# A change to a kernel

A Trainium2 kernel in Tile for eight cores. Each change is traced through the code before it is run; then its result is given, and at the end why.

## The inputs

From the reference program:

~~~python
D_MODEL = 2048
BATCH = 1
SEQ = 256
DEPTH = 1
CHUNK = 64
EPS = 1e-6
M_WIDTH = D_MODEL // 2
M_HEADS = 4
M_HEAD_DIM = M_WIDTH // M_HEADS
CONV_WIDTH = 4
S_WIDTH = D_MODEL // 4
S_GROUP = 16
S_GROUPS = S_WIDTH // S_GROUP
S_STATE = 64
STEP_MIN = 1e-3
STEP_MAX = 1e-1
N_BRANCH = 2
IN_COLS = 2 * M_WIDTH + S_WIDTH + N_BRANCH * D_MODEL
FFN_HIDDEN = ((-(-8 * D_MODEL // 3) + 255) // 256) * 256
kernel_name = 'hybrid_mlstm_s5_gated_block'
_first_inputs = setup_float32
_narrow_inputs = setup_float32
~~~

The reference program's inputs, by name, type and shape, before any split over the cores:

~~~text
x: bfloat16 [1, 256, 2048]
norm_mix_g: bfloat16 [1, 2048]
w_in: bfloat16 [1, 2048, 6656]
conv_w: bfloat16 [1, 4, 1024]
conv_b: bfloat16 [1, 1024]
w_q: bfloat16 [1, 4, 256, 256]
w_k: bfloat16 [1, 4, 256, 256]
w_v: bfloat16 [1, 4, 256, 256]
w_if: bfloat16 [1, 3072, 8]
b_if: bfloat16 [1, 8]
mh_norm_g: bfloat16 [1, 1024]
skip: bfloat16 [1, 1024]
w_up_m: bfloat16 [1, 1024, 2048]
s5_a_re: bfloat16 [1, 32, 64]
s5_a_im: bfloat16 [1, 32, 64]
s5_log_step: bfloat16 [1, 32]
s5_b_re: bfloat16 [1, 32, 64, 16]
s5_b_im: bfloat16 [1, 32, 64, 16]
s5_c_re: bfloat16 [1, 32, 16, 64]
s5_c_im: bfloat16 [1, 32, 16, 64]
s5_d: bfloat16 [1, 512]
w_glu: bfloat16 [1, 512, 512]
b_glu: bfloat16 [1, 512]
w_up_s: bfloat16 [1, 512, 2048]
b_gate: bfloat16 [1, 4096]
w_out: bfloat16 [1, 2048, 2048]
norm_ffn_g: bfloat16 [1, 2048]
w_ffn_gate: bfloat16 [1, 2048, 5632]
w_ffn_up: bfloat16 [1, 2048, 5632]
w_ffn_down: bfloat16 [1, 5632, 2048]
norm_final_g: bfloat16 [2048]
~~~

## The kernel

This version passes the check below. Parts that the changes do not touch are left out, as marked.

~~~python
import math
import numpy as np
import ml_dtypes
import concourse.bass as bass
from concourse import mybir
from concourse.libnrt import PhysicalAddress, logical_to_physical_core_id
from concourse.replica_groups import get_dma_mask_from_physical
BF = mybir.dt.bfloat16
F32 = mybir.dt.float32
AF = mybir.ActivationFunctionType
OP = mybir.AluOpType
ALL8 = ("core_a", "core_b", "hbm")
HEAD = ("core_a", "core_b")
EPS = 1e-6
MAGIC = 12582912.0
def input_shard_spec():
    return {
        "conv_w": (None, None, HEAD),
        "conv_b": (None, HEAD),
        "w_q": (None, HEAD, None, None),
        "w_k": (None, HEAD, None, None),
        "w_v": (None, HEAD, None, None),
# ... lines 23 to 64 left out
    pc = np.zeros((8, 128, 258))
# ... lines 66 to 73 left out
def kernel(tc, ins, outs):
    nc = tc.nc
    out = outs[0]
    V, S, G, T, SP = nc.vector, nc.scalar, nc.gpsimd, nc.tensor, nc.sync
# ... lines 78 to 81 left out
    pid = SP.partition_id()
    par = pid % 2
    hd = pid // 2
    SYNC = mybir.DependencyInfo(mybir.DependencyClass.Sync, mybir.DependencyReason.DATA)
# ... lines 86 to 92 left out
    ):
# ... lines 94 to 104 left out
        def sb(shape, dt, name):
            if name in places:
                p, o = places[name]
                return p.tile(shape, dt, name=name, tag=name, offset=o * 1024)
            return pool.tile(shape, dt, name=name)
        def tp(shape, dt, tag):
            return tmp.tile(shape, dt, name=tag, tag=tag)
        cnt = [0]
        def ps(shape, dt=F32):
            cnt[0] += 1
            return psp.tile(shape, dt, name="ps%d" % cnt[0], tag="b")
        def ld(out, in_, eng=None, after=None):
            d = (eng or SP).dma_start(out=out, in_=in_)
            if after is not None:
                tc.add_manual_dep(d.ins, after.ins.name, SYNC, reason="order of loads")
            return d
        with tc.manual_schedule():
# ... lines 122 to 136 left out
            pc = sb([128, 258], F32, "pc")
# ... lines 138 to 146 left out
            W = ins["w_in"][0].rearrange("(p k) c -> p k c", k=16)
            wx = sb([128, 16, 128], BF, "wx")
            wu = sb([128, 16, 64], BF, "wu")
            wop = sb([128, 16, 128], BF, "wop")
            wg = [sb([128, 16, 256], BF, "wg%d" % b) for b in range(2)]
            xT = sb([128, 16, 256], BF, "xT")
            for tt in range(2):
                for i in range(2):
                    ld(xs[:, tt, 1024 * i:1024 * i + 1024], xv[:, tt, 1024 * i:1024 * i + 1024])
            S.preload_act_table_set("natural_log_exp_and_others")
            ld(cb[:, 0:128], dcb[:, 0:128], S)
            ld(gmix[:], ins["norm_mix_g"][0].rearrange("(p k) -> p k", k=16), S)
# ... lines 159 to 163 left out
            for q in range(2):
                ld(ls[64 * q:64 * q + 64, :], lsv[q:q + 1, :].to_broadcast([64, 2]), G)
            for ri, nm in enumerate(("s5_b_re", "s5_b_im")):
                ld(sB[:, ri, :, :], ins[nm][0].rearrange("(j q) p c -> (q p) j c", j=2), G)
            for ri, nm in enumerate(("s5_c_re", "s5_c_im")):
                ld(sC[:, ri, :], ins[nm][0].rearrange("g c p -> (g c) p"), G)
            for i in range(2):
                ld(wx[:, 8 * i:8 * i + 8, :], W[:, 8 * i:8 * i + 8, bass.ds(pid * 128, 128)])
            ld(cf[:, 0:256], dcf[:, 0:256])
            ld(wu[:], W[:, :, bass.ds(2048 + pid * 64, 64)])
            ld(cb[:, 128:1024], dcb[:, 128:1024])
            wq = sb([128, 2, 256], BF, "wq")
# ... lines 176 to 180 left out
            wvv = ins["w_v"][0, 0].rearrange("(c p) e -> p c e", p=128)
            ld(wv[:, :, 0:128], wvv[:, :, bass.ds(par * 128, 128)])
            ld(wv[:, :, 128:256], wvv[:, :, bass.ds(128 - par * 128, 128)])
            WIF = ins["w_if"][0]
            ld(wif[:, 0:2, :], WIF[bass.ds(hd * 256, 256), :].rearrange("(c p) g -> p c g", p=128))
            ld(wif[:, 2:4, :], WIF[bass.ds(hd * 256 + 1024, 256), :].rearrange("(c p) g -> p c g", p=128))
            ld(wif[:, 4, :], WIF[bass.ds(pid * 128 + 2048, 128), :])
            ld(bifr[:], ins["b_if"][0].rearrange("(g o) -> g o", o=1))
            bgv = ins["b_gate"][0].rearrange("(b d) -> b d", b=2)
            for b in range(2):
                ld(prB[2 + 2 * b:4 + 2 * b, :], bgv[b, bass.ds(pid * 256, 256)].rearrange("(c p) -> c p", p=128))
            ld(wop[:], W[:, :, bass.ds(1024 + pid * 128, 128)])
            ld(prB[0:1, :], ins["mh_norm_g"][:, :])
            ld(prB[1:2, :], ins["skip"][:, :])
            ld(prB[6:8, :], ins["norm_ffn_g"][0].rearrange("(c p) -> c p", p=128))
            ld(prB[8:12, :], ins["b_glu"][0].rearrange("(c p) -> c p", p=128))
            ld(s5d[:], ins["s5_d"][0].rearrange("(p o) -> p o", o=1))
            ld(pc[:], dpc[bass.ds(pid, 1), :, :].rearrange("o p f -> (o p) f"))
            def load_gate(b, i, after=None):
                return ld(wg[b][:, 8 * i:8 * i + 8, :], W[:, 8 * i:8 * i + 8, bass.ds(2560 + b * 2048 + pid * 256, 256)], after=after)
            load_gate(1, 0)
            wglu = sb([128, 4, 512], BF, "wglu")
            wum = sb([128, 8, 256], BF, "wum")
            wus = sb([128, 4, 256], BF, "wus")
            xo = sb([128, 2, 256], BF, "xo")
            ident = cb[:, 0:128]
            negI = cb[:, 128:256]
# ... lines 208 to 216 left out
            with cc_cm as cc:
                sems = iter(cc.sems)
                def exch(dst, src, dst_tile, **kw):
                    sem = next(sems)
                    inc = cc.remote_dma_broadcast_einops(dst, src, remote_sem=sem, **kw)
                    cc.wait_inc(sem, inc, acquire=[dst_tile[:]])
                epst = sb([128, 1], F32, "epst")
                hpi = sb([128, 1], F32, "hpi")
                zero = sb([128, 1], F32, "zero")
                onec = sb([128, 1], F32, "onec")
                lne = sb([128, 1], F32, "lne")
                wz = sb([128, 512], BF, "wz")
                xm = sb([128, 2, 260], BF, "xm")
                V.memset(wz[:], 0.0)
                pair = (V.partition_id() // 2) * 2
                for t, v in ((epst, EPS), (hpi, math.pi / 2), (zero, 0.0), (onec, 1.0), (lne, math.log(EPS))):
                    V.memset(t[:], v)
                V.memset(xm[:, :, 0:4], 0.0)
                def warm(n):
                    pw_ = ps([128, 512])
                    for _ in range(n):
                        T.matmul(pw_[:, 0:256], lhsT=wz[:, 0:128], rhs=wz[:, 0:256], start=True, stop=True)
                warm(22)
                pcA = sb([128, 14], F32, "pcA")
                pcAb = sb([128, 8], BF, "pcAb")
# ... lines 242 to 262 left out
                def sumsq(eng, tt, slot, o, n):
                    jk = sb([128, 1024], BF, "jk%d" % jkn[0])
                    jkn[0] += 1
                    xa = xs[:, tt, o:o + n]
                    if eng is S:
                        S.activation(jk[:, 0:n], xa, AF.Square, accum_out=ss[:, tt, slot:slot + 1])
                    else:
                        V.scalar_tensor_tensor(out=jk[:, 0:n], in0=xa, scalar=1.0, in1=xa, op0=OP.mult, op1=OP.mult, accum_out=ss[:, tt, slot:slot + 1])
                def radd(tt):
                    V.tensor_reduce(out=sst[:, tt:tt + 1], in_=ss[:, tt, :], axis=mybir.AxisListType.X, op=OP.add)
                def rnorm(tt):
                    S.activation(r1[:, tt:tt + 1], sst[:, tt:tt + 1], AF.Ln, scale=1.0 / 2048, bias=epst[:])
                    S.activation(r1[:, tt:tt + 1], r1[:, tt:tt + 1], AF.Exp, scale=-0.5)
                def mkdg(tt):
                    V.tensor_scalar(out=dg[:, tt, :], in0=ident, scalar1=r1[:, tt:tt + 1], scalar2=None, op0=OP.mult)
                xsv = xs[:].rearrange("p tt (q k) -> p tt k q", k=16)
                ptb = {}
                def xpose(tt, b):
                    pt = ps([128, 4, 128])
                    for kk in range(4):
                        T.matmul(pt[:, kk, :], lhsT=xsv[:, tt, 4 * b + kk, :], rhs=dg[:, tt, :], start=True, stop=True)
                    ptb[tt, b] = pt
                def evac_dve(tt, b):
                    V.tensor_tensor(out=xT[:, 4 * b:4 * b + 4, tt * 128:tt * 128 + 128], in0=ptb[tt, b][:],
                                    in1=gmf[:, 4 * b:4 * b + 4].unsqueeze(2).to_broadcast([128, 4, 128]), op=OP.mult)
                def evac_act(tt, b):
                    for kk in range(4):
                        k = 4 * b + kk
                        S.activation(xT[:, k, tt * 128:tt * 128 + 128], ptb[tt, b][:, kk, :], AF.Copy, scale=gmf[:, k:k + 1])
                sumsq(S, 0, 0, 0, 1024)
                sumsq(S, 0, 1, 1024, 512)
# ... lines 294 to 298 left out
                sumsq(S, 1, 1, 512, 1024)
                S.activation(step[:], ls[:], AF.Exp)
                sumsq(V, 1, 2, 1536, 512)
                for b in range(4):
                    xpose(0, b)
                    if b == 1:
                        pA = ps([128, 14], BF)
                        T.transpose(pA[:, 0:10], prA[:], ident[0:10, 0:10])
                        T.transpose(pA[:, 10:14], prS[:], ident[0:4, 0:4])
                warm(2)
                V.tensor_copy(pcA[:], pA[:])
                radd(1)
# ... lines 311 to 320 left out
                G.tensor_tensor(out=turn[:], in0=aim, in1=step[:], op=OP.mult)
                G.tensor_scalar(out=turn[:], in0=turn[:], scalar1=1.0 / (2 * math.pi), scalar2=None, op0=OP.mult)
                G.tensor_tensor(out=ph[:], in0=iota.unsqueeze(1).to_broadcast([128, 2, 256]),
                                in1=turn[:].unsqueeze(2).to_broadcast([128, 2, 256]), op=OP.mult)
# ... lines 325 to 338 left out
                V.reciprocal(l2[:], l2[:])
                def proj(dst, w, c0, cn, ks=range(16)):
                    for k in ks:
                        T.matmul(dst, lhsT=w[:, k, c0:c0 + cn], rhs=xT[:, k, :], start=(k == 0), stop=(k == 15))
# ... lines 343 to 372 left out
                V.tensor_tensor(out=cfi[:], in0=cfi[:], in1=l2[:], op=OP.mult)
                cfrb = cfr[:].unsqueeze(2).to_broadcast([128, 2, 16])
                cfib = cfi[:].unsqueeze(2).to_broadcast([128, 2, 16])
                bb = sb([128, 2, 2, 16], F32, "bb")
                u1 = sb([128, 2, 2, 16], F32, "u1")
                for ri in range(2):
                    V.tensor_tensor(out=bb[:, :, ri, :], in0=sB[:, ri, :, :], in1=cfrb, op=OP.mult)
                    V.tensor_tensor(out=u1[:, :, ri, :], in0=sB[:, 1 - ri, :, :], in1=cfib, op=OP.mult)
                V.tensor_copy(xm[:, :, 4:260], rE[:, bass.ds(pair, 2), :])
                V.tensor_tensor(out=bb[:, :, 0, :], in0=bb[:, :, 0, :], in1=u1[:, :, 0, :], op=OP.subtract)
                V.tensor_tensor(out=bb[:, :, 1, :], in0=bb[:, :, 1, :], in1=u1[:, :, 1, :], op=OP.add)
                Z = sb([128, 2, 2, 64], BF, "Z")
                sC2 = sb([64, 2, 2, 64], BF, "sC2")
                G.tensor_copy(sC2[:], sC[:].unsqueeze(2).to_broadcast([64, 2, 2, 64]))
                pcg = sb([128, 256], BF, "pcg")
                G.tensor_copy(pcg[:], pc[:, 0:256])
                G.memset(rO[1][:], 0.0)
                for j in range(2):
                    V.tensor_tensor(out=Z[:, j, :, :].rearrange("p r (g c) -> p r g c", c=16),
                                    in0=bb[:, j, :, :].unsqueeze(2).to_broadcast([128, 2, 4, 16]),
                                    in1=maskc[:, 0, j, :].rearrange("p (g c) -> p g c", c=16).unsqueeze(1).to_broadcast([128, 2, 4, 16]),
                                    op=OP.mult)
                xmt = xm[:, :, 4:260]
                xc = sb([128, 2, 256], BF, "xc")
                for c in range(2):
                    pv = ps([128, 256])
                    for jj in range(4):
                        T.matmul(pv[:], lhsT=diag[:, 2 * jj + c, :], rhs=xm[:, c, 1 + jj:257 + jj], start=(jj == 0), stop=(jj == 3))
                    S.activation(xc[:, c, :], pv[:], AF.Silu, bias=pcA[:, 8 + c:9 + c])
                BT = sb([64, 2, 2, 128], BF, "BT")
                pz = ps([64, 2, 2, 128], BF)
# ... lines 404 to 407 left out
                CT = sb([128, 3, 2, 64], BF, "CT")
                pct = ps([128, 2, 64], BF)
                for ri in range(2):
                    T.transpose(pct[:, ri, :], sC2[:, ri, :, :].rearrange("p a b -> p (a b)"), ident[0:64, 0:64])
                V.tensor_tensor(out=CT[:, 0:2, :, :], in0=pct[:, 0, :].unsqueeze(1).unsqueeze(1).to_broadcast([128, 2, 2, 64]), in1=maskc, op=OP.mult)
                V.tensor_tensor(out=CT[:, 2, :, :], in0=pct[:, 1, :].unsqueeze(1).to_broadcast([128, 2, 64]), in1=maskc[:, 1, :, :], op=OP.mult)
                wifs = sb([128, 4, 8], BF, "wifs")
                V.tensor_scalar(out=wifs[:], in0=wif[:, 0:4, :], scalar1=0.5, scalar2=None, op0=OP.mult)
# ... lines 416 to 420 left out
                for w in (wq, wk):
                    pq = ps([128, 2, 256])
                    for e in range(2):
                        for c in range(2):
                            T.matmul(pq[:, e, :], lhsT=w[:, c, e * 128:e * 128 + 128], rhs=xc[:, c, :], start=(c == 0), stop=(c == 1))
                    pqk.append(pq)
                S.activation(qT[:], pqk[0][:], AF.Copy)
# ... lines 428 to 449 left out
                y2 = sb([128, 2, 2, 256], BF, "y2")
                csb = [cs[:, j, :].unsqueeze(1).to_broadcast([128, 2, 256]) for j in range(2)]
                snb = [sn[:, j, :].unsqueeze(1).to_broadcast([128, 2, 256]) for j in range(2)]
                V.tensor_tensor(out=y1[:, 0, :, :], in0=bu[:, 0, :, :], in1=csb[0], op=OP.mult)
                i_gp = V.tensor_scalar(out=gp[:], in0=pg[:], scalar1=bif8[:], scalar2=None, op0=OP.add)
                exch(rG[:].rearrange_multi_partition("(r g) t -> r g t", g=8), gp[:], rG, repeat="R g t -> S R g t")
                V.tensor_tensor(out=y2[:, 0, :, :], in0=bu[:, 0, :, :], in1=snb[0], op=OP.mult)
                load_gate(1, 1, after=i_gp)
                for i in range(2):
                    load_gate(0, i)
                ld(wus[:], ins["w_up_s"][0].rearrange("(r p) c -> p r c", p=128))
                ld(wglu[:], ins["w_glu"][0].rearrange("(r p) c -> p r c", p=128))
                ld(wum[:], ins["w_up_m"][0].rearrange("(r p) c -> p r c", p=128))
                ld(xo[:], xv[:, :, bass.ds(pid * 256, 256)])
                wout = sb([128, 8, 2, 256], BF, "wout")
                WO = ins["w_out"][0].rearrange("(r j p) c -> p r j c", j=2, p=128)
                ld(wout[:, :, 0, :], WO[:, :, 0, :])
                po = ps([128, 256])
                proj(po[:], wop, 0, 128, range(8))
                to = sb([128, 256], F32, "to")
                S.preload_act_table_set("natural_log_exp_and_others")
                gg = sb([128, 256], BF, "gg")
                S.activation(gg[0:64, :], rG[:], AF.Copy)
# ... lines 473 to 476 left out
                def zrot(j):
                    pr_ = ps([128, 2, 256])
                    T.matmul(pr_[:, 0, :], lhsT=ident, rhs=y1[:, j, 0, :], start=True, stop=False)
                    T.matmul(pr_[:, 0, :], lhsT=ident, rhs=y2[:, j, 1, :], start=False, stop=True)
                    T.matmul(pr_[:, 1, :], lhsT=ident, rhs=y1[:, j, 1, :], start=True, stop=False)
                    T.matmul(pr_[:, 1, :], lhsT=negI, rhs=y2[:, j, 0, :], start=False, stop=True)
                    pzr[j] = pr_
                zrot(0)
                zrot(1)
                pB = ps([128, 12], BF)
                T.transpose(pB[:], prB[:], ident[0:12, 0:12])
                pcB = sb([128, 12], F32, "pcB")
                pcH = sb([128, 12], F32, "pcH")
                S.activation(pcB[:], pB[:], AF.Copy)
                G.tensor_scalar(out=pcH[:], in0=pcB[:], scalar1=0.5, scalar2=None, op0=OP.mult)
                s5f = sb([64, 1], F32, "s5f")
                G.tensor_copy(s5f[:], s5d[:])
                sk = sb([128, 2], F32, "sk")
                skx = sb([128, 256], F32, "skx")
                sky = sb([128, 256], F32, "sky")
                qa = sb([128, 256], F32, "qa")
                pif = ps([128, 2, 256])
                for i in (1, 0):
                    T.matmul(pif[:, i, :], lhsT=pcg[:, 128 * i:128 * i + 128], rhs=gg[:], start=True, stop=True)
                proj(po[:], wop, 0, 128, range(8, 16))
                psc = ps([128, 384])
                for e in range(2):
# ... lines 504 to 511 left out
                def scan(j):
                    mb = mag[:, j:j + 1].to_broadcast([128, 256])
                    for ri in range(2):
                        V.tensor_tensor_scan(out=zz[:, j, ri, :], data0=mb, data1=pzr[j][:, ri, :], initial=0.0, op0=OP.mult, op1=OP.add)
                lf = sb([128, 256], F32, "lf")
                S.activation(lf[:], pif[:, 1, :], AF.Abs)
                S.activation(lf[:], lf[:], AF.Exp, scale=-1.0)
                S.activation(lf[:], lf[:], AF.Ln, bias=1.0)
                S.activation(vs[:], pvs[:], AF.Copy)
                scan(0)
                G.tensor_tensor(out=y1[:, 0, :, :], in0=zz[:, 0, :, :], in1=csb[0], op=OP.mult)
                G.tensor_tensor(out=y2[:, 0, :, :], in0=zz[:, 0, :, :], in1=snb[0], op=OP.mult)
                G.tensor_tensor(out=y1[:, 0, 0, :], in0=y1[:, 0, 0, :], in1=y2[:, 0, 1, :], op=OP.subtract)
                G.tensor_tensor(out=y2[:, 0, 0, :], in0=y2[:, 0, 0, :], in1=y1[:, 0, 1, :], op=OP.add)
                scan(1)
                V.tensor_tensor(out=y1[:, 1, :, :], in0=zz[:, 1, :, :], in1=csb[1], op=OP.mult)
                V.tensor_tensor(out=y2[:, 1, :, :], in0=zz[:, 1, :, :], in1=snb[1], op=OP.mult)
                pg1 = ps([128, 2, 256])
                proj(pg1[:, 0, :], wg[1], 0, 128)
                py = ps([64, 256])
                T.matmul(py[:], lhsT=CT[:, 0, 1, :], rhs=y1[:, 1, 0, :], start=True, stop=False)
                T.matmul(py[:], lhsT=CT[:, 1, 1, :], rhs=y2[:, 1, 1, :], start=False, stop=False)
                T.matmul(py[:], lhsT=CT[:, 2, 1, :], rhs=y2[:, 1, 0, :], start=False, stop=False)
                T.matmul(py[:], lhsT=CT[:, 2, 1, :], rhs=y1[:, 1, 1, :], start=False, stop=False)
                T.matmul(py[:], lhsT=CT[:, 0, 0, :], rhs=y1[:, 0, 0, :], start=False, stop=False)
                T.matmul(py[:], lhsT=CT[:, 2, 0, :], rhs=y2[:, 0, 0, :], start=False, stop=True)
                scm = sb([128, 384], F32, "scm")
                V.scalar_tensor_tensor(out=lf[:], in0=pif[:, 1, :], scalar=0.0, in1=lf[:], op0=OP.min, op1=OP.subtract)
                Fc = sb([128, 256], F32, "Fc")
                V.tensor_tensor_scan(out=Fc[:], data0=onec[:].to_broadcast([128, 256]), data1=lf[:], initial=0.0, op0=OP.mult, op1=OP.add)
                av = sb([128, 256], F32, "av")
                V.tensor_tensor(out=av[:], in0=pif[:, 0, :], in1=Fc[:], op=OP.subtract)
# ... lines 544 to 548 left out
                Mx = sb([128, 256], F32, "Mx")
                V.tensor_tensor_scan(out=Mx[:], data0=zero[:].to_broadcast([128, 256]), data1=av[:], initial=0.0, op0=OP.add, op1=OP.max)
                V.tensor_tensor(out=scm[:], in0=psc[:], in1=mask, op=OP.mult)
                dd0 = sb([128, 384], F32, "dd0")
                S.activation(dd0[:, 0:256], Mx[:], AF.Exp, scale=-1.0, bias=ac[:, 0:1])
                S.activation(dd0[:, 256:384], Mx[:, 128:256], AF.Exp, scale=-1.0, bias=ac[:, 1:2])
                e2 = sb([128, 256], F32, "e2")
                G.tensor_tensor(out=e2[:], in0=Fc[:], in1=Mx[:], op=OP.add)
                G.tensor_scalar(out=e2[:], in0=e2[:], scalar1=-27.0, scalar2=14.0, op0=OP.max, op1=OP.min)
                G.tensor_scalar(out=sk[:], in0=pc[:, 256:258], scalar1=pcB[:, 1:2], scalar2=None, op0=OP.mult)
                G.tensor_scalar(out=skx[:], in0=xc[:, 0, :], scalar1=sk[:, 0:1], scalar2=None, op0=OP.mult)
                G.tensor_scalar(out=sky[:], in0=xc[:, 1, :], scalar1=sk[:, 1:2], scalar2=None, op0=OP.mult)
                G.tensor_tensor(out=skx[:], in0=sky[:], in1=skx[:], op=OP.add)
                ys = sb([64, 256], F32, "ys")
                yw = sb([64, 256], F32, "yw")
                gs = sb([64, 256], BF, "gs")
                V.scalar_tensor_tensor(out=ys[:], in0=uT[:], scalar=s5f[:], in1=py[:], op0=OP.mult, op1=OP.add)
                S.activation(yw[:], ys[:], AF.Square, scale=math.sqrt(0.044715))
                S.activation(e2[:], e2[:], AF.Exp, scale=-2.0, bias=lne[:])
                sc = sb([128, 384], BF, "sc")
                V.scalar_tensor_tensor(out=sc[:], in0=dd0[:], scalar=1.0, in1=scm[:], op0=OP.min, op1=OP.mult)
                V.scalar_tensor_tensor(out=yw[:], in0=yw[:], scalar=1.0, in1=ys[:], op0=OP.add, op1=OP.mult)
                V.tensor_scalar(out=yw[:], in0=yw[:], scalar1=-26.0, scalar2=None, op0=OP.max)
                V.tensor_scalar(out=to[:], in0=po[:], scalar1=-40.0, scalar2=None, op0=OP.max)
                proj(pg1[:, 1, :], wg[1], 128, 128)
                pn = [ps([128, 256]) for _ in range(2)]
                pd = ps([128, 256])
                for dst, l0, l1 in ((pn[1], vs[:, 0, 128:256], vs[:, 1, 128:256]), (pn[0], vs[:, 0, 0:128], vs[:, 1, 0:128]), (pd, ones, ones)):
                    T.matmul(dst[:], lhsT=l0, rhs=sc[:, 0:256], start=True, stop=False)
                    T.matmul(dst[:, 128:256], lhsT=l1, rhs=sc[:, 256:384], start=False, stop=True)
                sq = sb([128, 2, 256], BF, "sq")
                zt = sb([128, 256], F32, "zt")
                S.activation(yw[:], yw[:], AF.Exp, scale=-1.5957691216)
                S.activation(sq[:, 1, :], pn[1][:], AF.Square)
                S.activation(sq[:, 0, :], pn[0][:], AF.Square)
                S.activation(zt[:], pd[:], AF.Square, scale=math.sqrt(EPS))
                V.tensor_tensor(out=zt[:], in0=zt[:], in1=e2[:], op=OP.max)
                pg0 = [ps([128, 256]) for _ in range(2)]
                proj(pg0[0][:], wg[0], 0, 128, range(4))
                pss = ps([128, 256])
                for e in (1, 0):
                    T.matmul(pss[:], lhsT=ones, rhs=sq[:, e, :], start=(e == 1), stop=(e == 0))
                V.scalar_tensor_tensor(out=zt[:], in0=pss[:], scalar=1.0 / 256, in1=zt[:], op0=OP.mult, op1=OP.add)
                S.activation(yw[:], yw[:], AF.Ln, bias=1.0)
                S.activation(to[:], to[:], AF.Exp, scale=-1.0)
                S.activation(yw[:], yw[:], AF.Exp, scale=-1.0)
                S.activation(to[:], to[:], AF.Ln, bias=1.0)
                S.activation(zt[:], zt[:], AF.Ln)
                S.activation(to[:], to[:], AF.Exp, scale=-1.0)
                S.activation(zt[:], zt[:], AF.Exp, scale=-0.5)
                G.tensor_tensor(out=skx[:], in0=to[:], in1=skx[:], op=OP.mult)
                i_gs = V.tensor_tensor(out=gs[:], in0=yw[:], in1=ys[:], op=OP.mult)
                exch(rS[:], gs[:], rS, repeat="R p f -> S p R f")
                proj(pg0[0][:], wg[0], 0, 128, range(4, 16))
                V.scalar_tensor_tensor(out=qa[:], in0=pn[0][:], scalar=pcB[:, 0:1], in1=to[:], op0=OP.mult, op1=OP.mult)
                S.preload_act_table_set("silu_and_others")
                om = sb([128, 256], F32, "om")
                omb = sb([128, 256], BF, "omb")
                V.tensor_tensor(out=om[:], in0=qa[:], in1=zt[:], op=OP.mult)
                i_om = V.tensor_tensor(out=omb[:], in0=om[:], in1=skx[:], op=OP.add)
                exch(rM[:], omb[:], rM, repeat="R p f -> S p R f")
                yr = sb([128, 4, 256], BF, "yr")
                V.tensor_copy(yr[0:64, :, :], rS[:, 0:8:2, :])
                V.tensor_copy(yr[64:128, :, :], rS[:, 1:8:2, :])
                proj(pg0[1][:], wg[0], 128, 128, range(10))
                WG = ins["w_ffn_gate"][0].rearrange("(r j p) c -> p r j c", j=2, p=128)
                WU = ins["w_ffn_up"][0].rearrange("(r j p) c -> p r j c", j=2, p=128)
                wf = [None, None]
                def load_f(j, i, g, after=None):
                    if wf[j] is None:
                        wf[j] = sb([128, 8, 1408], BF, "wf%d" % j)
                    ld(wf[j][:, 2 * i:2 * i + 2, 704 * g:704 * g + 704], (WU if g else WG)[:, 2 * i:2 * i + 2, j, :], after=after)
                ld(wout[:, :, 1, :], WO[:, :, 1, :], after=i_gs)
                load_f(0, 0, 0, after=i_om)
                load_f(0, 0, 1)
                load_f(0, 1, 0)
                gt = [sb([128, 2, 256], F32, "gt%d" % b) for b in range(2)]
                yg = sb([128, 4, 256], BF, "yg")
                def gate(c):
                    S.activation(gt[1][:, c, :], pg1[:, c, :], AF.Tanh, scale=0.5, bias=pcH[:, 4 + c:5 + c])
                    S.activation(gt[0][:, c, :], pg0[c][:], AF.Tanh, scale=0.5, bias=pcH[:, 2 + c:3 + c])
                gate(0)
                for c in range(4):
                    pgl = ps([128, 256])
                    for r in range(4):
                        T.matmul(pgl[:], lhsT=wglu[:, r, c * 128:c * 128 + 128], rhs=yr[:, r, :], start=(r == 0), stop=(r == 3))
                    S.activation(yg[:, c, :], pgl[:], AF.Tanh, scale=0.5, bias=pcH[:, 8 + c:9 + c])
                    V.scalar_tensor_tensor(out=yg[:, c, :], in0=yg[:, c, :], scalar=1.0, in1=yr[:, c, :], op0=OP.add, op1=OP.mult)
                i_mg = None
                for c in range(2):
                    if c == 1:
                        proj(pg0[1][:], wg[0], 128, 128, range(10, 16))
                        gate(1)
                    pym = ps([128, 256])
                    for r in range(8):
                        T.matmul(pym[:], lhsT=wum[:, r, c * 128:c * 128 + 128], rhs=rM[:, r, :], start=(r == 0), stop=(r == 7))
                    pys = ps([128, 256])
                    for r in range(4):
                        T.matmul(pys[:], lhsT=wus[:, r, c * 128:c * 128 + 128], rhs=yg[:, r, :], start=(r == 0), stop=(r == 3))
                    m0 = tp([128, 256], F32, "m0")
                    m1 = tp([128, 256], F32, "m1")
                    mg = sb([128, 256], BF, "mg%d" % c)
                    V.scalar_tensor_tensor(out=m0[:], in0=gt[0][:, c, :], scalar=1.0, in1=pym[:], op0=OP.add, op1=OP.mult)
                    V.scalar_tensor_tensor(out=m1[:], in0=gt[1][:, c, :], scalar=1.0, in1=pys[:], op0=OP.add, op1=OP.mult)
                    i_mg = V.scalar_tensor_tensor(out=mg[:], in0=m1[:], scalar=0.5, in1=m0[:], op0=OP.mult, op1=OP.add)
                    exch(rMg[c][:], mg[:], rMg[c], repeat="R p f -> S p R f")
                xoT = sb([128, 2, 256], BF, "xoT")
                pxo = ps([128, 2, 256], BF)
                for c in range(2):
                    for tt in range(2):
                        T.transpose(pxo[:, c, tt * 128:tt * 128 + 128], xo[:, tt, c * 128:c * 128 + 128], ident)
                load_f(0, 1, 1, after=i_mg)
                load_f(0, 2, 0)
                V.tensor_copy(xoT[:], pxo[:])
                xog = sb([128, 2, 256], F32, "xog")
                gfn = sb([128, 2], F32, "gfn")
                V.tensor_copy(gfn[:], pcH[:, 6:8])
                for c in range(2):
                    V.tensor_scalar(out=xog[:, c, :], in0=xoT[:, c, :], scalar1=pcB[:, 6 + c:7 + c], scalar2=None, op0=OP.mult)
                warm(12)
                px = [ps([128, 256]) for _ in range(2)]
                def wo_mm(j, c, rs=range(8)):
                    for r in rs:
                        T.matmul(px[c][:], lhsT=wout[:, r, j, c * 128:c * 128 + 128], rhs=rMg[j][:, r, :],
                                 start=(j == 0 and r == 0), stop=(j == 1 and r == 7))
                wo_mm(0, 0)
# ... lines 675 to 677 left out
                wo_mm(1, 1)
                x1 = sb([128, 2, 256], BF, "x1")
                x1q = sb([128, 2, 256], BF, "x1q")
                S.preload_act_table_set("natural_log_exp_and_others")
                xgs = []
                for c in range(2):
                    xg = sb([128, 256], BF, "xg%d" % c)
                    i_xg = V.scalar_tensor_tensor(out=xg[:], in0=px[c][:], scalar=pcH[:, 6 + c:7 + c], in1=xog[:, c, :], op0=OP.mult, op1=OP.add)
                    exch(rX[c][:], xg[:], rX[c], repeat="R p f -> S p R f")
                    i_x1 = V.scalar_tensor_tensor(out=x1[:, c, :], in0=px[c][:], scalar=0.5, in1=xoT[:, c, :], op0=OP.mult, op1=OP.add)
                    S.activation(x1q[:, c, :], x1[:, c, :], AF.Square)
                pf = [ps([128, 2, 256]) for _ in range(5)] + [ps([128, 256])]
                r2 = sb([128, 256], F32, "r2")
                def ffn_mm(i, j, rs=range(8)):
                    if i == 5:
                        for r in rs:
                            T.matmul(pf[5][:], lhsT=wf[j][:, r, 640:768], rhs=rX[j][:, r, :], start=(j == 0 and r == 0), stop=(j == 1 and r == 7))
                        return
                    for gu, o in ((0, i * 128), (1, 768 + i * 128)):
                        for r in rs:
                            T.matmul(pf[i][:, gu, :], lhsT=wf[j][:, r, o:o + 128], rhs=rX[j][:, r, :],
                                     start=(j == 0 and r == 0 and gu == 0), stop=(j == 1 and r == 7 and gu == 1))
                load_f(0, 2, 1, after=i_x1)
                load_f(0, 3, 0)
                load_f(0, 3, 1)
                for i in range(4):
                    load_f(1, i, 0)
                    load_f(1, i, 1)
                WD = ins["w_ffn_down"][0]
                wfd = []
# ... lines 708 to 720 left out
                pxr = ps([128, 2, 256], BF)
                warm(6)
                for c in range(2):
                    for tt in range(2):
                        T.transpose(pxr[:, tt, c * 128:c * 128 + 128], x1[:, c, tt * 128:tt * 128 + 128], ident)
                for rr in range(4):
                    for i in (5, 0, 1, 2, 3, 4):
# ... lines 728 to 741 left out
                for i in range(2):
                    T.matmul(pr2[:], lhsT=ones[0:8, :], rhs=rQ[:, i, :], start=(i == 0), stop=(i == 1))
                S.activation(r2[:], pr2[:], AF.Ln, scale=1.0 / 2048, bias=epst[:])
                S.activation(r2[:], r2[:], AF.Exp, scale=-0.5)
                S.preload_act_table_set("silu_and_others")
                hT = sb([128, 6, 256], BF, "hT")
                G.memset(hT[64:128, 5, :], 0.0)
# ... lines 749 to 753 left out
                for i in (5, 0, 1, 2, 3, 4):
# ... lines 755 to 768 left out
                    if i == 4:
                        V.tensor_tensor(out=hT[0:64, 5, :], in0=ga[0:64, 5, :], in1=ub[0:64, 5, :], op=OP.mult)
                S.preload_act_table_set("natural_log_exp_and_others")
                srv = selres.rearrange("p (tt h m) -> p tt h m", tt=2, h=2)
                ov = out[0].rearrange("(tt r q) (fc j f) -> j tt q fc r f", tt=2, r=8, fc=4, j=2)
# ... lines 774 to 776 left out
                def down_mm(part, k, js=range(6)):
                    tt, fcs = dparts[part]
                    if part not in dbs:
                        dbs[part] = sb([128, len(fcs), 512], BF, "db%d" % part)
                    if (part, k) not in pds:
                        pds[part, k] = [ps([128, 256]) for _ in range(2)] if part == 4 else [ps([128, 512])]
                    w = 512 // len(pds[part, k])
                    for h, pdn in enumerate(pds[part, k]):
                        for i in js:
                            o = fcs[k] * 512 + h * w
                            T.matmul(pdn[:], lhsT=hT[:, i, tt * 128:tt * 128 + 128], rhs=wfd[i][:, o:o + w], start=(i == 0), stop=(i == 5))
# ... lines 788 to 800 left out
                def gather(tt, fcs):
                    if tt not in pz2:
                        pz2[tt] = [ps([64, 256]) for _ in range(2)]
                        for h in range(2):
                            T.matmul(pz2[tt][h][:], lhsT=srv[:, 0, h, 0:64], rhs=rR[:, tt, :], start=True, stop=False)
                    for part, (t, fs) in enumerate(dparts):
                        for k, fc in enumerate(fs):
                            if t == tt and fc in fcs:
                                for h in range(2):
                                    T.matmul(pz2[tt][h][:], lhsT=wide[:, 67 - fc:131 - fc], rhs=rD[part][:, k, cols[h]], start=False, stop=(fc == 3))
                def stats(tt):
                    s3[tt] = sb([64, 2], F32, "s3%d" % tt)
                    jkf = sb([64, 512], F32, "jkf%d" % tt)
                    zg[tt] = sb([64, 512], F32, "zg%d" % tt)
                    for h in range(2):
                        S.activation(jkf[:, cols[h]], pz2[tt][h][:], AF.Square, accum_out=s3[tt][:, h:h + 1])
                        V.tensor_tensor(out=zg[tt][:, cols[h]], in0=pz2[tt][h][:], in1=gf[:, cols[h]], op=OP.mult)
                def scale(tt):
                    ps3 = ps([64, 1])
                    for h in range(2):
                        T.matmul(ps3[:], lhsT=sel2[0:64, 0:64], rhs=s3[tt][:, h:h + 1], start=(h == 0), stop=(h == 1))
                    r3[tt] = sb([64, 1], F32, "r3%d" % tt)
                    S.activation(r3[tt][:], ps3[:], AF.Ln, scale=1.0 / 2048, bias=epst[0:64, :])
                    S.activation(r3[tt][:], r3[tt][:], AF.Exp, scale=-0.5)
                ob = [sb([128, 256], BF, "ob%d" % j) for j in range(2)]
                def emit(tt):
                    V.tensor_scalar(out=ob[tt][0:64, :], in0=zg[tt][:, cols[0]], scalar1=r3[tt][:], scalar2=None, op0=OP.mult)
                    S.activation(ob[tt][64:128, :], zg[tt][:, cols[1]], AF.Copy, scale=r3[tt][:])
                def store(eng, tt, j):
                    return eng.dma_start(out=ov[j, tt].rearrange("q fc r f -> (q fc) r f"), in_=rO[tt][64 * j:64 * j + 64, :, :])
# ... lines 831 to 853 left out
                for j in range(2):
                    st = store(SP, 0, j)
                    tc.add_manual_dep(st.ins, i_db.ins.name, SYNC, reason="order of stores")
# ... lines 857 to 877 left out
~~~

## The check

Each version is built for the chip and then run in the instruction-level simulator with its race detector on. The run must end, and the outputs must be finite and agree with the reference within bounds. A version can fail by a data race, a semaphore race, a deadlock, NaN or inf, wrong values, a read of memory that it has not written, or a refusal by the build. The simulator fills memory that was never written with NaN and refuses most reads of bytes that still belong to an earlier tile. Tile gives a tile its slot at its first write; tiles of one tag take their slots in the order in which the code first writes them, while other ready work may be reordered; a deadlock over slots is found when the kernel is built.

## Change 1, to the kernel above

~~~diff
--- before.py
+++ after.py
@@ -229,6 +229,7 @@
                 xm = sb([128, 2, 260], BF, "xm")
                 V.memset(wz[:], 0.0)
                 pair = (V.partition_id() // 2) * 2
+                parG = G.partition_id() % 2
                 for t, v in ((epst, EPS), (hpi, math.pi / 2), (zero, 0.0), (onec, 1.0), (lne, math.log(EPS))):
                     V.memset(t[:], v)
                 V.memset(xm[:, :, 0:4], 0.0)
@@ -460,7 +461,6 @@
                 ld(wus[:], ins["w_up_s"][0].rearrange("(r p) c -> p r c", p=128))
                 ld(wglu[:], ins["w_glu"][0].rearrange("(r p) c -> p r c", p=128))
                 ld(wum[:], ins["w_up_m"][0].rearrange("(r p) c -> p r c", p=128))
-                ld(xo[:], xv[:, :, bass.ds(pid * 256, 256)])
                 wout = sb([128, 8, 2, 256], BF, "wout")
                 WO = ins["w_out"][0].rearrange("(r j p) c -> p r j c", j=2, p=128)
                 ld(wout[:, :, 0, :], WO[:, :, 0, :])
@@ -489,11 +489,11 @@
                 pcH = sb([128, 12], F32, "pcH")
                 S.activation(pcB[:], pB[:], AF.Copy)
                 G.tensor_scalar(out=pcH[:], in0=pcB[:], scalar1=0.5, scalar2=None, op0=OP.mult)
+                pcQ = sb([128, 2], F32, "pcQ")
+                G.tensor_scalar(out=pcQ[:], in0=pcB[:, 6:8], scalar1=0.25, scalar2=None, op0=OP.mult)
                 s5f = sb([64, 1], F32, "s5f")
                 G.tensor_copy(s5f[:], s5d[:])
-                sk = sb([128, 2], F32, "sk")
                 skx = sb([128, 256], F32, "skx")
-                sky = sb([128, 256], F32, "sky")
                 qa = sb([128, 256], F32, "qa")
                 pif = ps([128, 2, 256])
                 for i in (1, 0):
@@ -517,17 +517,21 @@
                 S.activation(lf[:], pif[:, 1, :], AF.Abs)
                 S.activation(lf[:], lf[:], AF.Exp, scale=-1.0)
                 S.activation(lf[:], lf[:], AF.Ln, bias=1.0)
+                S.preload_act_table_set("exp_and_others")
+                S.activation(to[:], po[:], AF.Tanh, scale=0.5)
                 S.activation(vs[:], pvs[:], AF.Copy)
+                S.activation(to[:], to[:], AF.Identity, bias=onec[:])
                 scan(0)
                 G.tensor_tensor(out=y1[:, 0, :, :], in0=zz[:, 0, :, :], in1=csb[0], op=OP.mult)
                 G.tensor_tensor(out=y2[:, 0, :, :], in0=zz[:, 0, :, :], in1=snb[0], op=OP.mult)
                 G.tensor_tensor(out=y1[:, 0, 0, :], in0=y1[:, 0, 0, :], in1=y2[:, 0, 1, :], op=OP.subtract)
                 G.tensor_tensor(out=y2[:, 0, 0, :], in0=y2[:, 0, 0, :], in1=y1[:, 0, 1, :], op=OP.add)
+                G.tensor_scalar(out=skx[:], in0=xc[:, bass.ds(parG, 1), :].rearrange("p o t -> p (o t)"), scalar1=pcB[:, 1:2], scalar2=None, op0=OP.mult)
                 scan(1)
                 V.tensor_tensor(out=y1[:, 1, :, :], in0=zz[:, 1, :, :], in1=csb[1], op=OP.mult)
                 V.tensor_tensor(out=y2[:, 1, :, :], in0=zz[:, 1, :, :], in1=snb[1], op=OP.mult)
-                pg1 = ps([128, 2, 256])
-                proj(pg1[:, 0, :], wg[1], 0, 128)
+                pg1 = [ps([128, 256]), None]
+                proj(pg1[0][:], wg[1], 0, 128)
                 py = ps([64, 256])
                 T.matmul(py[:], lhsT=CT[:, 0, 1, :], rhs=y1[:, 1, 0, :], start=True, stop=False)
                 T.matmul(py[:], lhsT=CT[:, 1, 1, :], rhs=y2[:, 1, 1, :], start=False, stop=False)
@@ -554,23 +558,22 @@
                 S.activation(dd0[:, 256:384], Mx[:, 128:256], AF.Exp, scale=-1.0, bias=ac[:, 1:2])
                 e2 = sb([128, 256], F32, "e2")
                 G.tensor_tensor(out=e2[:], in0=Fc[:], in1=Mx[:], op=OP.add)
-                G.tensor_scalar(out=e2[:], in0=e2[:], scalar1=-27.0, scalar2=14.0, op0=OP.max, op1=OP.min)
-                G.tensor_scalar(out=sk[:], in0=pc[:, 256:258], scalar1=pcB[:, 1:2], scalar2=None, op0=OP.mult)
-                G.tensor_scalar(out=skx[:], in0=xc[:, 0, :], scalar1=sk[:, 0:1], scalar2=None, op0=OP.mult)
-                G.tensor_scalar(out=sky[:], in0=xc[:, 1, :], scalar1=sk[:, 1:2], scalar2=None, op0=OP.mult)
-                G.tensor_tensor(out=skx[:], in0=sky[:], in1=skx[:], op=OP.add)
+                G.tensor_tensor(out=skx[:], in0=to[:], in1=skx[:], op=OP.mult)
+                gt = [sb([128, 2, 256], F32, "gt%d" % b) for b in range(2)]
+                def gate(b, c):
+                    S.activation(gt[b][:, c, :], (pg0, pg1)[b][c][:], AF.Tanh, scale=0.5, bias=pcH[:, 2 + 2 * b + c:3 + 2 * b + c])
                 ys = sb([64, 256], F32, "ys")
                 yw = sb([64, 256], F32, "yw")
                 gs = sb([64, 256], BF, "gs")
+                sc = sb([128, 384], BF, "sc")
                 V.scalar_tensor_tensor(out=ys[:], in0=uT[:], scalar=s5f[:], in1=py[:], op0=OP.mult, op1=OP.add)
                 S.activation(yw[:], ys[:], AF.Square, scale=math.sqrt(0.044715))
+                V.scalar_tensor_tensor(out=sc[:], in0=dd0[:], scalar=1.0, in1=scm[:], op0=OP.min, op1=OP.mult)
+                V.tensor_scalar(out=e2[:], in0=e2[:], scalar1=-27.0, scalar2=14.0, op0=OP.max, op1=OP.min)
                 S.activation(e2[:], e2[:], AF.Exp, scale=-2.0, bias=lne[:])
-                sc = sb([128, 384], BF, "sc")
-                V.scalar_tensor_tensor(out=sc[:], in0=dd0[:], scalar=1.0, in1=scm[:], op0=OP.min, op1=OP.mult)
                 V.scalar_tensor_tensor(out=yw[:], in0=yw[:], scalar=1.0, in1=ys[:], op0=OP.add, op1=OP.mult)
-                V.tensor_scalar(out=yw[:], in0=yw[:], scalar1=-26.0, scalar2=None, op0=OP.max)
-                V.tensor_scalar(out=to[:], in0=po[:], scalar1=-40.0, scalar2=None, op0=OP.max)
-                proj(pg1[:, 1, :], wg[1], 128, 128)
+                pg0 = [ps([128, 256]), None]
+                proj(pg0[0][:], wg[0], 0, 128, range(9))
                 pn = [ps([128, 256]) for _ in range(2)]
                 pd = ps([128, 256])
                 for dst, l0, l1 in ((pn[1], vs[:, 0, 128:256], vs[:, 1, 128:256]), (pn[0], vs[:, 0, 0:128], vs[:, 1, 0:128]), (pd, ones, ones)):
@@ -578,39 +581,36 @@
                     T.matmul(dst[:, 128:256], lhsT=l1, rhs=sc[:, 256:384], start=False, stop=True)
                 sq = sb([128, 2, 256], BF, "sq")
                 zt = sb([128, 256], F32, "zt")
-                S.activation(yw[:], yw[:], AF.Exp, scale=-1.5957691216)
                 S.activation(sq[:, 1, :], pn[1][:], AF.Square)
                 S.activation(sq[:, 0, :], pn[0][:], AF.Square)
                 S.activation(zt[:], pd[:], AF.Square, scale=math.sqrt(EPS))
+                S.activation(yw[:], yw[:], AF.Tanh, scale=0.7978845608)
                 V.tensor_tensor(out=zt[:], in0=zt[:], in1=e2[:], op=OP.max)
-                pg0 = [ps([128, 256]) for _ in range(2)]
-                proj(pg0[0][:], wg[0], 0, 128, range(4))
+                proj(pg0[0][:], wg[0], 0, 128, range(9, 13))
                 pss = ps([128, 256])
                 for e in (1, 0):
                     T.matmul(pss[:], lhsT=ones, rhs=sq[:, e, :], start=(e == 1), stop=(e == 0))
+                proj(pg0[0][:], wg[0], 0, 128, range(13, 16))
                 V.scalar_tensor_tensor(out=zt[:], in0=pss[:], scalar=1.0 / 256, in1=zt[:], op0=OP.mult, op1=OP.add)
-                S.activation(yw[:], yw[:], AF.Ln, bias=1.0)
-                S.activation(to[:], to[:], AF.Exp, scale=-1.0)
-                S.activation(yw[:], yw[:], AF.Exp, scale=-1.0)
-                S.activation(to[:], to[:], AF.Ln, bias=1.0)
-                S.activation(zt[:], zt[:], AF.Ln)
-                S.activation(to[:], to[:], AF.Exp, scale=-1.0)
-                S.activation(zt[:], zt[:], AF.Exp, scale=-0.5)
-                G.tensor_tensor(out=skx[:], in0=to[:], in1=skx[:], op=OP.mult)
-                i_gs = V.tensor_tensor(out=gs[:], in0=yw[:], in1=ys[:], op=OP.mult)
+                G.tensor_scalar(out=zt[:], in0=zt[:], scalar1=-0.5, scalar2=None, op0=OP.pow)
+                i_gs = V.scalar_tensor_tensor(out=gs[:], in0=yw[:], scalar=1.0, in1=ys[:], op0=OP.add, op1=OP.mult)
                 exch(rS[:], gs[:], rS, repeat="R p f -> S p R f")
-                proj(pg0[0][:], wg[0], 0, 128, range(4, 16))
-                V.scalar_tensor_tensor(out=qa[:], in0=pn[0][:], scalar=pcB[:, 0:1], in1=to[:], op0=OP.mult, op1=OP.mult)
-                S.preload_act_table_set("silu_and_others")
+                V.tensor_tensor(out=qa[:], in0=to[:], in1=pn[0][:], op=OP.mult)
                 om = sb([128, 256], F32, "om")
                 omb = sb([128, 256], BF, "omb")
-                V.tensor_tensor(out=om[:], in0=qa[:], in1=zt[:], op=OP.mult)
+                V.scalar_tensor_tensor(out=om[:], in0=qa[:], scalar=pcB[:, 0:1], in1=zt[:], op0=OP.mult, op1=OP.mult)
                 i_om = V.tensor_tensor(out=omb[:], in0=om[:], in1=skx[:], op=OP.add)
                 exch(rM[:], omb[:], rM, repeat="R p f -> S p R f")
+                gate(1, 0)
+                gate(0, 0)
+                pg1[1] = ps([128, 256])
+                proj(pg1[1][:], wg[1], 128, 128)
+                gate(1, 1)
                 yr = sb([128, 4, 256], BF, "yr")
                 V.tensor_copy(yr[0:64, :, :], rS[:, 0:8:2, :])
                 V.tensor_copy(yr[64:128, :, :], rS[:, 1:8:2, :])
-                proj(pg0[1][:], wg[0], 128, 128, range(10))
+                pg0[1] = ps([128, 256])
+                proj(pg0[1][:], wg[0], 128, 128, range(5))
                 WG = ins["w_ffn_gate"][0].rearrange("(r j p) c -> p r j c", j=2, p=128)
                 WU = ins["w_ffn_up"][0].rearrange("(r j p) c -> p r j c", j=2, p=128)
                 wf = [None, None]
@@ -618,27 +618,23 @@
                     if wf[j] is None:
                         wf[j] = sb([128, 8, 1408], BF, "wf%d" % j)
                     ld(wf[j][:, 2 * i:2 * i + 2, 704 * g:704 * g + 704], (WU if g else WG)[:, 2 * i:2 * i + 2, j, :], after=after)
-                ld(wout[:, :, 1, :], WO[:, :, 1, :], after=i_gs)
-                load_f(0, 0, 0, after=i_om)
-                load_f(0, 0, 1)
-                load_f(0, 1, 0)
-                gt = [sb([128, 2, 256], F32, "gt%d" % b) for b in range(2)]
+                ld(xo[:], xv[:, :, bass.ds(pid * 256, 256)], after=i_om)
+                ld(wout[:, :, 1, :], WO[:, :, 1, :])
+                load_f(0, 0, 0)
                 yg = sb([128, 4, 256], BF, "yg")
-                def gate(c):
-                    S.activation(gt[1][:, c, :], pg1[:, c, :], AF.Tanh, scale=0.5, bias=pcH[:, 4 + c:5 + c])
-                    S.activation(gt[0][:, c, :], pg0[c][:], AF.Tanh, scale=0.5, bias=pcH[:, 2 + c:3 + c])
-                gate(0)
                 for c in range(4):
                     pgl = ps([128, 256])
                     for r in range(4):
                         T.matmul(pgl[:], lhsT=wglu[:, r, c * 128:c * 128 + 128], rhs=yr[:, r, :], start=(r == 0), stop=(r == 3))
-                    S.activation(yg[:, c, :], pgl[:], AF.Tanh, scale=0.5, bias=pcH[:, 8 + c:9 + c])
+                    S.activation(yg[:, c, :], pgl[:], AF.Tanh, scale=0.25, bias=pcH[:, 8 + c:9 + c])
                     V.scalar_tensor_tensor(out=yg[:, c, :], in0=yg[:, c, :], scalar=1.0, in1=yr[:, c, :], op0=OP.add, op1=OP.mult)
                 i_mg = None
                 for c in range(2):
                     if c == 1:
-                        proj(pg0[1][:], wg[0], 128, 128, range(10, 16))
-                        gate(1)
+                        proj(pg0[1][:], wg[0], 128, 128, range(5, 16))
+                        gate(0, 1)
+                        load_f(0, 0, 1, after=i_mg)
+                        load_f(0, 1, 0)
                     pym = ps([128, 256])
                     for r in range(8):
                         T.matmul(pym[:], lhsT=wum[:, r, c * 128:c * 128 + 128], rhs=rM[:, r, :], start=(r == 0), stop=(r == 7))
@@ -661,11 +657,8 @@
                 load_f(0, 2, 0)
                 V.tensor_copy(xoT[:], pxo[:])
                 xog = sb([128, 2, 256], F32, "xog")
-                gfn = sb([128, 2], F32, "gfn")
-                V.tensor_copy(gfn[:], pcH[:, 6:8])
                 for c in range(2):
                     V.tensor_scalar(out=xog[:, c, :], in0=xoT[:, c, :], scalar1=pcB[:, 6 + c:7 + c], scalar2=None, op0=OP.mult)
-                warm(12)
                 px = [ps([128, 256]) for _ in range(2)]
                 def wo_mm(j, c, rs=range(8)):
                     for r in rs:
@@ -682,9 +675,9 @@
                 xgs = []
                 for c in range(2):
                     xg = sb([128, 256], BF, "xg%d" % c)
-                    i_xg = V.scalar_tensor_tensor(out=xg[:], in0=px[c][:], scalar=pcH[:, 6 + c:7 + c], in1=xog[:, c, :], op0=OP.mult, op1=OP.add)
+                    i_xg = V.scalar_tensor_tensor(out=xg[:], in0=px[c][:], scalar=pcQ[:, c:c + 1], in1=xog[:, c, :], op0=OP.mult, op1=OP.add)
                     exch(rX[c][:], xg[:], rX[c], repeat="R p f -> S p R f")
-                    i_x1 = V.scalar_tensor_tensor(out=x1[:, c, :], in0=px[c][:], scalar=0.5, in1=xoT[:, c, :], op0=OP.mult, op1=OP.add)
+                    i_x1 = V.scalar_tensor_tensor(out=x1[:, c, :], in0=px[c][:], scalar=0.25, in1=xoT[:, c, :], op0=OP.mult, op1=OP.add)
                     S.activation(x1q[:, c, :], x1[:, c, :], AF.Square)
                 pf = [ps([128, 2, 256]) for _ in range(5)] + [ps([128, 256])]
                 r2 = sb([128, 256], F32, "r2")
~~~

### Trace

1. The hunks in order:
 - H1 adds `parG = G.partition_id() % 2`.
 - H2 removes the early `xo` load.
 - H3 adds `pcQ` [128,2] F32 and drops `sk`, `sky`.
 - H4 preloads `exp_and_others`, makes `to` from `po` by Tanh and Identity on ScalarE, builds `skx` with a `parG` slice of `xc`, and splits `pg1` into two PSUM tiles.
 - H5 moves the `e2` clamp to VectorE, `skx *= to` earlier and `gt`/`gate` up, drops the `yw` and `to` clamps, and starts `pg0[0]` before `pn`.
 - H6 replaces the Exp/Ln chains by Tanh and `pow`, reorders `qa`/`om`, and issues the gates and `pg1[1]` after the `rM` exchange.
 - H7 moves `xo`, `wout` and `load_f` loads and changes the GLU scale to 0.25.
 - H8 drops `gfn` and `warm(12)`.
 - H9 uses `pcQ` and 0.25.

2. Scale of `to`. Before, Exp(-x), Ln(1+.), Exp(-.) give sigmoid(po). Now `AF.Tanh, scale=0.5` and `AF.Identity, bias=onec[:]` give 1+tanh(po/2) = 2·sigmoid(po). `onec` is memset to 1.0 early on VectorE. So `to` carries a factor 2.
 - `qa = to*pn[0]` and `om = qa*pcB[:,0:1]*zt` carry 2, `skx = to*skx` carries 2, and `omb` is twice its old value.

3. Scale of `gs`. `yw` is (0.044715·y²+1)·y. The old result was ys·sigmoid(1.5957691216·yw). The new one is ys·(1+tanh(0.7978845608·yw)), and 2·0.7978845608 = 1.5957691216, so it is exactly twice. The removed clamp at -26 guarded Exp against overflow, and Tanh saturates instead. `yr` therefore carries 2.

4. Does the factor cancel everywhere?
 - GLU: `pgl` doubles, scale 0.5 becomes 0.25, and the bias `pcH[:, 8+c]` still holds half of `b_glu`. The Tanh argument is unchanged.
 - `yg = (tanh+1)*yr` doubles, so `pys` doubles. `pym` doubles through `rM`. `m0` and `m1` double, and `mg = 0.5*m1+m0` doubles. The `px` sums double.
 - Before, `xg` used `pcH` (0.5·g) and `x1` used 0.5. Now `pcQ` = 0.25·`pcB[:, 6:8]` and 0.25 halve both. `pcQ[:, c:c+1]` maps to column 6+c. The two uses agree, and a power of two costs bf16 no mantissa.

5. Gate bias indices. Old: branch 1 used 4+c, branch 0 used 2+c. New: `2+2*b+c` gives 2,3 for b=0 and 4,5 for b=1. `(pg0, pg1)[b][c]` is read when called: `gate(1,0)`, `gate(0,0)` follow both element 0 definitions, `gate(1,1)` follows `pg1[1]`, and `gate(0,1)` follows the last part of `pg0[1]`. No call meets `None`.

6. Skip term. Is `xc[:, parG, :]` the block that `sk` used to choose? `rE[:, ds(pair,2)]` puts blocks pair and pair+1 in `xm`, with `pair = 2*(pid//2)`, so the own block sits at index pid%2. The value load also puts `par*128` in `wv` columns 0:128, and `pn[0]` uses those as own. The mask in `pc[:, 256:258]` is filled on left-out lines, but own-block selection fits everything printed.
 - Shape: `xc` [128,2,256] sliced to [128,1,256], then [128,256]. The step along partitions is untouched. Index 0 or 1 is in bounds. `xc` is written by the Silu activations before, `pcB` by ScalarE before, and GpSimd reads SBUF only.

7. `zt`. It is `pss/256 + max(EPS·pd², e2)`. `e2` is clamped to [-27,14] before Exp(-2·e2+ln EPS), so it lies between about e^-42 and e^40: positive and finite. `pow` -0.5 equals the old Exp(-0.5·Ln). Both operands are SBUF, as GpSimd needs by the Trainium skill's PSUM page. The Trainium skill does not say whether GpSimd has `pow`; this stays a small build risk.

8. Operand rules on VectorE: `qa` has one PSUM input (`pn[0]`), the `zt` combine one (`pss`), `ys` one (`py`). `e2`'s clamp is SBUF. All tiles start at the same quadrant in the code shown, unless placed otherwise, which tiles of 128 partitions cannot be.

9. Tables. After `lf`'s Ln, `exp_and_others` must serve Tanh, Copy, Identity, Exp, Square. The ScalarE page of the Trainium skill lists exp and tanh together there, with cheap functions as filler in every set. No Ln remains between that preload and the next `natural_log_exp_and_others` before `x1q` on the printed lines; 544 to 548 and 675 to 677 are left out.

10. PSUM slots, tag "b", with the pool size left out; 8 banks are the most. First writes: `po`, `pzr[0]`, `pzr[1]`, `pB`, `pif`, `psc`, the `pvs` group, `pg1[0]`, `py`, `pg0[0]`, `pn[1]`, `pn[0]`, `pd`, `pss`, `pg1[1]`, `pg0[1]`, `pgl`.
 - Up to `py` the order is as before, and `po` is freed earlier by ScalarE's Tanh, which waits for nothing later on TensorE.
 - `pg0[0]` then lives with `pg1[0]`; `py`, `pif`, `psc` are freed by `ys`, `av`, `scm`, none of which needs `pg0[0]`. With `pn` ×2, `pd`, `pss` the long-lived count is 6.
 - `pg1[1]` and `pg0[1]` make 8 only if none has been freed. `sq`, `zt` and `qa` free `pn`, `pd`, `pss` and depend only on work issued earlier. `gate(1,0)`, `gate(0,0)` free two more.
 - Through `pgl`, `pym`, `pys`, only `pg0[1]` and at most `pg1[1]` are carried. No cycle appears. Each gate accumulation has its own tile, so splitting `pg0[0]` into ranges 0–8, 9–12, 13–15 keeps start at k=0 and stop at 15. `pg0[1]`: 0–4, 5–15, complete.

11. In-order queues. GpSimd: `skx` slice after the zz rotation, then the `e2` add (needs `Fc`, `Mx`), then `skx*=to`, then `pow`. VectorE: `sc`, the `e2` clamp (waits for the GpSimd add), `yw`, zt max (waits for Exp of `e2`), zt combine (waits for `pss`), `gs`, `qa`, `om` (waits for `pow`). ScalarE: `dd0`, Square of `ys`, Exp of `e2`, `sq`, `zt`, Tanh of `yw`, gates. Each wait points at an instruction earlier in the other queue. TensorE's earlier need of `wg[0]` meets loads ordered only after `i_gp`.

12. Loads. `xo` now waits for `i_om`; its readers are the `pxo` transposes, printed later, so it is written before it is read. `load_f(0,0,1, after=i_mg)` runs at c==1, where `i_mg` is the first trip's instruction, not `None`. Pieces of `wf0`: (0,0),(0,1),(1,0),(1,1),(2,0),(2,1),(3,0),(3,1), all present. Removed names `sk`, `sky`, `gfn` have no printed reader left.

13. Overlays through `places` are left out. Could `gt` share bytes with `wg[1]`, still read by `pg1[1]` after `gate(1,0)`? The printed lines do not show it, so it cannot be decided. Space shrinks: `sk`, `sky`, `gfn` go, 8 bytes of `pcQ` come.

14. Exchange calls keep their order `rS`, `rM`, `rMg`, so the semaphore iterator hands out the same ones.

15. Weighing: the factors of 2 cancel, no read precedes its write, and no slot cycle is visible. The riskiest new access is the `parG` read of `xc`, closed by `pair = (V.partition_id() // 2) * 2` fixing the own block at pid%2. The residual doubts are `pow` on GpSimd and unseen placements. The forecast is a pass.

Verdict before the run: it passes the check (chance of passing: 80 in 100).

### Result

The version was refused by the build.

~~~text
AssertionError: tensor_scalar on nc.gpsimd: op0=pow and op1=bypass must each be one of bypass, add, subtract, mult, max, min, is_equal, is_gt, is_ge, is_le, is_lt, the Pool engine's TENSOR_SCALAR op set (neuron-cc: NCC_IXCG966 "Instruction engine check failed (Pool)"; a bit-vector op pair is a Vector-engine-only form there, NCC_IBIR766). not_equal and the bit-vector ops run on nc.vector.tensor_scalar; divide, pow, mod and abs_max on neither engine's tensor_scalar
~~~

## Trying a fix

Step 7 names this as a risk but does not settle it. The message refuses `op0=pow` in a `tensor_scalar` on `nc.gpsimd`; `op1=bypass` is what `scalar2=None` leaves. The added line `G.tensor_scalar(out=zt[:], in0=zt[:], scalar1=-0.5, scalar2=None, op0=OP.pow)` is the only printed `OP.pow`. The message bars `pow` from either engine's `tensor_scalar`, so moving the line to `V` would not help. A repair has to supply `zt` to the power -0.5 before `om` reads it. The deleted `AF.Ln` and `AF.Exp, scale=-0.5` on ScalarE give exactly that. The Ln and the Exp share `natural_log_exp_and_others`, and the Tanh of `gate` that follows needs `exp_and_others` again, so both sets are preloaded around the pair. The Tanh forms of `to` and `yw`, the doubled scale and the early gates all stay.

~~~diff
--- before.py
+++ after.py
@@ -593,5 +593,8 @@
                 proj(pg0[0][:], wg[0], 0, 128, range(13, 16))
                 V.scalar_tensor_tensor(out=zt[:], in0=pss[:], scalar=1.0 / 256, in1=zt[:], op0=OP.mult, op1=OP.add)
-                G.tensor_scalar(out=zt[:], in0=zt[:], scalar1=-0.5, scalar2=None, op0=OP.pow)
+                S.preload_act_table_set("natural_log_exp_and_others")
+                S.activation(zt[:], zt[:], AF.Ln)
+                S.activation(zt[:], zt[:], AF.Exp, scale=-0.5)
+                S.preload_act_table_set("exp_and_others")
                 i_gs = V.scalar_tensor_tensor(out=gs[:], in0=yw[:], scalar=1.0, in1=ys[:], op0=OP.add, op1=OP.mult)
                 exch(rS[:], gs[:], rS, repeat="R p f -> S p R f")
~~~

No `pow` remains on the printed lines. `zt` is positive, and exp(-0.5·ln(zt)) is the form that passed before. ScalarE waits only for the combine that reads `pss`, whose inputs are issued earlier, so no cycle arises. The `Tanh` of `yw` comes before the switch and the gates after it. No tile is added. What remains is a second fault that the refusal hid: a left-out placement of `gt`, `to` or `skx`, or the `parG` slice. Chance of passing: 82 in 100.

The patched version passed the check.

The run confirms that replacing the one `pow` line clears the refusal and that the version then passes in the simulator; it was not run on a chip. The patch cures the fault for the check. It gives up one part of the change: `zt` no longer goes to GpSimd, and ScalarE again runs `AF.Ln` and `AF.Exp`, with a preload on each side. No run tested whether the two preloads are needed. The try says too much where it says that the Tanh of `gate` needs `exp_and_others`: the ScalarE page of the Trainium skill lists tanh in `sigmoid_and_others` as well, and the kernel before the change ran these gates after a preload of `silu_and_others`.

## Why change 1 failed

The deciding rule comes from the message: a GpSimd `tensor_scalar` takes only ops of the Pool engine's set, and `pow` lies outside it, on VectorE's `tensor_scalar` too. The assertion fires as the instruction is built, before any scheduling or simulation. Before the change the same value was formed by a Ln and an Exp on ScalarE, and the printed GpSimd `tensor_scalar` calls used only `mult`, `max` and `min`.

On a chip. The build refuses this version, so no program exists and nothing reaches a chip.

The trace in hindsight. Step 7 met the line and left it open. It checked that the operands lie in SBUF and that `zt` is positive, and put down the op itself as "a small build risk". Whether that op is legal for this instruction on this engine was the deciding question. Step 15 then kept `pow` as a residual doubt, ranked the `parG` read of `xc` as the riskiest new access, and forecast a pass.

The printed code held a warning, not proof: `pow` was the one op new to GpSimd's `tensor_scalar` on the printed lines, and the change put it in place of a pair on ScalarE.

The scale recount in steps 2 to 4 holds: the factor 2 is undone by `pcQ` and 0.25. Step 9's remark that no Ln remains on the printed lines before the preload ahead of `x1q` fits the failing version. The patched version has one again, so it loads the Ln set before it and `exp_and_others` after it. The trace named no second fault, and the patched version showed none.

To carry over. When a change moves arithmetic to a GpSimd `tensor_scalar`, check each of its ops against the Pool set the message lists; `pow` is refused there and on VectorE's `tensor_scalar`, while for a positive value an Ln and an Exp on ScalarE give the same power and were accepted here.
